# A change to a kernel

A Trainium2 kernel in raw Bass. Each change is traced through the code before it is run; then its result is given, and at the end why.

## The inputs

From the reference program:

~~~python
D_MODEL = 1024
BATCH = 1
SEQ = 1024
DEPTH = 2
N_MIXERS = 2
N_MLA = (DEPTH + 1) // 2
N_LRU = DEPTH // 2
MLA_HEADS = 8
QK_NOPE_DIM = 128
QK_ROPE_DIM = 64
V_HEAD_DIM = 128
Q_LORA_RANK = 384
KV_LORA_RANK = 256
ROPE_THETA = 10000.0
Q_BLOCK = 128
ATTN_SCALE = 1.0 / math.sqrt(QK_NOPE_DIM + QK_ROPE_DIM)
LRU_WIDTH = D_MODEL
LRU_BLOCKS = 8
LRU_BLOCK_SIZE = LRU_WIDTH // LRU_BLOCKS
CONV_WIDTH = 4
LRU_C = 8.0
FFN_HIDDEN = 4 * D_MODEL
NORM_EPS = 1e-6
kernel_name = "hybrid_mla_rglru_sandwich_trunk"
_drawn_inputs = setup_inputs
def setup_inputs(seed: int = 0) -> dict:
    key = jax.random.key(seed)
    ks = jax.random.split(key, 24)
    f32 = jnp.float32
    def nrm(k, shape, fan_in):
        return jax.random.normal(k, shape, f32) * (fan_in ** -0.5)
    def gain(k, shape):
        return 1.0 + 0.05 * jax.random.normal(k, shape, f32)
    x = jax.random.normal(ks[0], (BATCH, SEQ, D_MODEL), f32)
    positions = jnp.broadcast_to(jnp.arange(SEQ, dtype=jnp.int32), (BATCH, SEQ))
    mla_in = Q_LORA_RANK + KV_LORA_RANK + QK_ROPE_DIM
    u = jax.random.uniform(ks[14], (N_LRU, LRU_WIDTH), f32, 0.9, 0.999)
    s0 = u ** (1.0 / LRU_C)
    lam = jnp.log(s0) - jnp.log1p(-s0)
    return {
        "x": x,
        "positions": positions,
        "mix_pre_norm": gain(ks[1], (DEPTH, D_MODEL)),
        "mix_post_norm": gain(ks[2], (DEPTH, D_MODEL)),
        "ffn_pre_norm": gain(ks[3], (DEPTH, D_MODEL)),
        "ffn_post_norm": gain(ks[4], (DEPTH, D_MODEL)),
        "mla_w_in": nrm(ks[5], (N_MLA, D_MODEL, mla_in), D_MODEL),
        "mla_q_norm": gain(ks[6], (N_MLA, Q_LORA_RANK)),
        "mla_kv_norm": gain(ks[7], (N_MLA, KV_LORA_RANK)),
        "mla_w_uq": nrm(ks[8], (N_MLA, Q_LORA_RANK, MLA_HEADS * (QK_NOPE_DIM + QK_ROPE_DIM)), Q_LORA_RANK),
        "mla_w_ukv": nrm(ks[9], (N_MLA, KV_LORA_RANK, MLA_HEADS * (QK_NOPE_DIM + V_HEAD_DIM)), KV_LORA_RANK),
        "mla_w_o": nrm(ks[10], (N_MLA, MLA_HEADS * V_HEAD_DIM, D_MODEL), MLA_HEADS * V_HEAD_DIM),
        "lru_w_in": nrm(ks[11], (N_LRU, D_MODEL, 2 * LRU_WIDTH), D_MODEL),
        "lru_conv_w": nrm(ks[12], (N_LRU, CONV_WIDTH, LRU_WIDTH), CONV_WIDTH),
        "lru_conv_b": 0.01 * jax.random.normal(ks[13], (N_LRU, LRU_WIDTH), f32),
        "lru_w_a": nrm(ks[15], (N_LRU, LRU_BLOCKS, LRU_BLOCK_SIZE, LRU_BLOCK_SIZE), LRU_BLOCK_SIZE),
        "lru_b_a": 0.01 * jax.random.normal(ks[16], (N_LRU, LRU_WIDTH), f32),
        "lru_w_x": nrm(ks[17], (N_LRU, LRU_BLOCKS, LRU_BLOCK_SIZE, LRU_BLOCK_SIZE), LRU_BLOCK_SIZE),
        "lru_b_x": 0.01 * jax.random.normal(ks[18], (N_LRU, LRU_WIDTH), f32),
        "lru_lambda": lam,
        "lru_w_out": nrm(ks[19], (N_LRU, LRU_WIDTH, D_MODEL), LRU_WIDTH),
        "ffn_w_up": nrm(ks[20], (DEPTH, D_MODEL, FFN_HIDDEN), D_MODEL),
        "ffn_w_down": nrm(ks[21], (DEPTH, FFN_HIDDEN, D_MODEL), FFN_HIDDEN),
    }
def setup_inputs(seed=0):
    import zlib
    import numpy as np
    out = dict(_drawn_inputs(seed))
    spreads = {}
    factors = {'lru_conv_b': 4.212, 'lru_b_a': 63.146, 'lru_b_x': 24.706}
    for name, (base, spread) in spreads.items():
        noise = np.random.default_rng([zlib.crc32(name.encode()), seed]).standard_normal(out[name].shape)
        drawn = base * np.exp(spread * noise) if base else spread * noise
        out[name] = __import__('jax').numpy.asarray(drawn.astype(out[name].dtype))
    for name, factor in factors.items():
        out[name] = (out[name] * factor).astype(out[name].dtype)
    return out
~~~

## The kernel

This version passes the check below. Parts that the changes do not touch are left out, as marked.

~~~python
from collections import namedtuple
from contextlib import ExitStack
import numpy as np
import concourse.bass as bass
from concourse import mybir
F32 = mybir.dt.float32
F32R = mybir.dt.float32r
BF16 = mybir.dt.bfloat16
I32 = mybir.dt.int32
ACT = mybir.ActivationFunctionType
ALU = mybir.AluOpType
AX = mybir.AxisListType
P = 128
D = 1024
SEQ = 1024
TB = SEQ // P
KT = D // P
HALF = 512
# ... lines 19 to 22 left out
QK, KK = QRANK // P, KVRANK // P
# ... lines 24 to 31 left out
FFN = 4 * D
FG = 4
MLP_GROUPS = FFN // P // FG
CONV = 4
CH = D // P
# ... lines 37 to 39 left out
KB = 1024
# ... lines 41 to 43 left out
AT_W = AT_RAW + 16 * KB
def inverse_frequencies():
    return (ROPE_THETA ** (-np.arange(0, ROPE, 2) / ROPE)).astype(np.float32)
def trunk(nc, x, positions, inv_freq, gains, qkv_gain, w_in_q, w_in_kv, w_heads, w_rope, w_o,
          w_rec, w_gate, w_ax, lru_vec, w_out, w_up, w_down, out):
    base = (nc.sbuf_base + 31) // 32 * 32
    def at(name, shape, dtype, offset):
        return nc.alloc_sbuf_tensor_at(name, [P, *shape], dtype, offset=base + offset)
    with ExitStack() as ctx:
        def sems(stage, *names):
            return namedtuple(stage, names)(*(ctx.enter_context(nc.semaphore(f"{stage}_{n}")) for n in names))
        xs = [nc.dram_tensor(f"x_after_{n}", (TB, P, D), F32, kind="Internal").ap() for n in range(3)]
        ps = ctx.enter_context(nc.psum_tensor("ps", [P, 8, HALF], F32))
# ... lines 57 to 61 left out
        junk = at("junk", [D], BF16, 2048)
        stat = at("stat", [6, 6, TB], F32, 4096)
# ... lines 64 to 68 left out
        stat1 = at("stat1", [3, 2 * TB], F32, 5856)
        hth = at("hth", [KT, SEQ], F32R, AT_HT)
# ... lines 71 to 77 stand in the diff
        def three_passes(pe, dst, wh, wl, xh, xl, first, last):
            pe.matmul(dst, wh, xh, start=first, stop=False)
            pe.matmul(dst, wh, xl, start=False, stop=False)
# ... lines 81 to 120 stand in the diff
                    act.wait_ge(copies, step + 1)
                    act.activation(rows[:, step, :], psf[:, step % 2 * D:step % 2 * D + D], ACT.Copy).then_inc(E.y_ready, 1)
                act.wait_ge(E.y_ready, post(n, step + 1))
                act.wait_ge(E.ss_x, pre(min(n, 3), max(0, step - 1)) if n < 4 else pre(3, TB))
                act.wait_ge(E.ss_y, post(n, step))
                act.activation(junk[:], rows[:, step, :], ACT.Square,
                               accum_out=stat[:, 0, n, step:step + 1]).then_inc(E.ss_y, 1)
            tb = step - 1
            if 0 <= tb < TB and n < 4:
                if n > 0:
                    act.wait_ge(E.x_new, post(n, tb + 1))
                else:
                    act.wait_ge(*x_loaded(n, tb))
# ... lines 134 to 140 stand in the diff
                act.wait_ge(E.turned, pre(n, tb + 1))
                src = psf[:, 2 * D + tb % 2 * D:3 * D + tb % 2 * D].rearrange("p (f t) -> p f t", f=KT)
                act.activation(hth[:, :, tb * P:(tb + 1) * P], src, ACT.Copy).then_inc(E.ht_hi, 1)
        def end_gpsimd(pool, n, step):
            if step < TB and n > 0:
                col = slice(step, step + 1)
                pool.wait_ge(E.ss_y, post(n, step + 1))
                pool.tensor_scalar(stat[:, 1, n, col], stat[:, 0, n, col], 1.0 / D, NORM_EPS, ALU.mult, ALU.add).then_inc(E.var_y, 1)
                pool.wait_ge(E.var_y, post(n, step + 1))
                pool.tensor_tensor(stat[:, 2, n, col], stat[:, 1, n, col], power[:], ALU.pow).then_inc(E.rstd_y, 1)
# ... lines 151 to 157 stand in the diff
                if n < 4:
                    pool.wait_ge(E.ss_x, pre(n, tb + 1))
                    pool.tensor_scalar(stat[:, 4, n, col], stat[:, 3, n, col], 1.0 / D, NORM_EPS, ALU.mult, ALU.add).then_inc(E.var_x, 1)
                    pool.wait_ge(E.var_x, pre(n, tb + 1))
                    pool.tensor_tensor(stat[:, 5, n, col], stat[:, 4, n, col], power[:], ALU.pow).then_inc(E.rstd_x, 1)
        def end_vector(dve, n, step):
            tb = step - 1
            if 0 <= tb < TB and n > 0:
                if tb == 0:
# ... lines 167 to 173 stand in the diff
                    dve.wait_ge(E.gain_in, gains_loaded(n))
                if n == 0:
                    dve.wait_ge(*x_loaded(n, tb))
# ... lines 177 to 184 stand in the diff
                src = psf[:, 2 * D + tb % 2 * D:3 * D + tb % 2 * D].rearrange("p (f t) -> p f t", f=KT)
                dst = slice(tb * P, (tb + 1) * P)
                dve.tensor_tensor(htl[:, :, dst], src, f32(hth[:, :, dst]), ALU.subtract).then_inc(E.ht_lo, 1)
        def end_tensor(pe, n, tb):
            if not 0 <= tb < TB or n == 4:
                return
            pe.wait_ge(E.hn, pre(n, tb + 1))
            if tb >= 2:
                pe.wait_ge(E.ht_lo, pre(n, tb - 1))
            for f in range(KT):
                col = 2 * D + tb % 2 * D + f * P
# ... lines 196 to 202 stand in the diff
        PROJ = {n: sems(f"proj{n}", "raw_in0", "raw_in1", "raw_in2", "raw_in3", "w_hi", "w_lo", "a_hi", "a_lo", "y_done")
                for n in (1, 3)}
        def proj_loads(sp, n, w, chunks):
            q = PROJ[n]
            for k in chunks:
                if k >= 4:
                    sp.wait_ge(q.w_lo, k - 3)
                sp.dma_start(raw[:, k % 4, :], w[k]).then_inc((q.raw_in0, q.raw_in1, q.raw_in2, q.raw_in3)[k % 4], 16)
# ... lines 211 to 227 left out
        def proj_tensor(pe, n):
            q = PROJ[n]
            for step in range(STEPS):
                if step < TB:
# ... lines 232 to 234 left out
                    for k in range(KT):
# ... lines 236 to 239 left out
                        for c in range(D // HALF):
                            dst = ps[:, tb % 2 * 2 + c, :]
                            cut = slice(c * HALF, (c + 1) * HALF)
                            mm = three_passes(pe, dst, hth[:, k, blk], htl[:, k, blk], wo_h[k][:, cut], wo_l[k][:, cut],
                                              k == 0, k == KT - 1)
                    mm.then_inc(q.y_done, 1)
                end_tensor(pe, n, step - 3)
        u_h = at("u_h", [FG, SEQ], F32R, AT_W)
        u_l = at("u_l", [FG, SEQ], F32R, AT_W + 16 * KB)
        dn_h = at("dn_h", [FG, D], F32R, AT_W + 32 * KB)
        dn_l = at("dn_l", [FG, D], F32R, AT_W + 48 * KB)
        up_h = [at(f"up_h{s}", [KT, P], F32R, AT_W + (72 - 8 * s) * KB) for s in range(2)]
        up_l = [at(f"up_l{s}", [KT, P], F32R, AT_W + (76 - 8 * s) * KB) for s in range(2)]
        relu = at("relu", [2, HALF], F32, AT_W + 80 * KB)
        squared = at("squared", [2, HALF], F32, AT_W + 84 * KB)
        MLP = {n: sems(f"mlp{n}", "raw_in0", "raw_in1", "raw_in2", "raw_in3", "w_hi", "w_lo", "up_done", "relu", "sq",
# ... lines 256 to 268 stand in the diff
            def load(src, row, slot, split_before):
                sp.wait_ge(q.w_lo, split_before)
                sp.dma_start(raw[:, slot, :], src[layer, row]).then_inc(ins[slot], 16)
            def group(g, last):
                rows_ = [sp.snap(g * FG + i) for i in range(2, FG + 2)] if not isinstance(g, int) else [g * FG + i for i in range(2, FG + 2)]
                load(w_up, rows_[0], 0, 8 * g + 1)
                load(w_down, rows_[0], 1, 8 * g + 2)
                load(w_up, rows_[1], 2, 8 * g + 3)
                load(w_down, rows_[1], 3, 8 * g + 4)
# ... lines 278 to 285 left out
        def mlp_chunk(n, g, kind, i):
            slot = SLOT[kind, i % FG]
            early = (kind, i) in (("down", 0), ("down", 1))
# ... lines 289 to 291 left out
            return slot, arrived, dn_h[:, i, :], dn_l[:, i, :]
        def mlp_first_up(n, i):
            return i, 16, up_h[i][:].rearrange("p a b -> p (a b)"), up_l[i][:].rearrange("p a b -> p (a b)")
        def split_hi(act, q, chunk):
            slot, arrived, hi, lo = chunk
            act.wait_ge((q.raw_in0, q.raw_in1, q.raw_in2, q.raw_in3)[slot], arrived)
            act.activation(hi, raw[:, slot, 0:hi.shape[1]], ACT.Copy).then_inc(q.w_hi, 1)
        def split_lo(dve, q, chunk, count):
            slot, arrived, hi, lo = chunk
            dve.wait_ge(q.w_hi, count)
# ... lines 302 to 310 stand in the diff
                    act.activation(relu[:, i % 2, :], ps[:, 4 + i % 4, :], ACT.Relu).then_inc(q.relu, 1)
                    act.wait_ge(q.relu, 8 * g + i + 1)
                    act.activation(u_h[:, ft, half * HALF:(half + 1) * HALF], relu[:, i % 2, :], ACT.Square).then_inc(q.u_hi, 1)
# ... lines 314 to 333 stand in the diff
                group(g, False)
                act.wait_ge(q.down_done, 8 * g + 8)
# ... lines 336 to 344 stand in the diff
                    dve.tensor_tensor(u_l[:, ft, cut], squared[:, i % 2, :], f32(u_h[:, ft, cut]), ALU.subtract).then_inc(q.u_lo, 1)
# ... lines 346 to 368 stand in the diff
                for tb in range(TB):
                    add(g, tb, q.y_sum)
            group(MLP_GROUPS - 1, True)
            dve.wait_ge(q.y_sum, 1 + TB * (MLP_GROUPS - 1))
            for step in range(STEPS):
# ... lines 374 to 381 stand in the diff
            pool.memset(rows[:], 0.0).then_inc(q.y_sum, 1)
            def group(g):
                for i in range(2 * FG):
                    pool.wait_ge(q.relu, 8 * g + i + 1)
                    if i >= 2:
                        pool.wait_ge(q.u_lo, 8 * g + i - 1)
                    pool.tensor_tensor(squared[:, i % 2, :], relu[:, i % 2, :], relu[:, i % 2, :], ALU.mult).then_inc(q.sq, 1)
            with pool.Fori(0, MLP_GROUPS - 1) as g:
                group(g)
# ... lines 391 to 399 stand in the diff
                        pe.wait_ge(q.w_lo, 8 * g + (5 if ft == 2 else 7))
                    if i >= 4:
                        pe.wait_ge(q.relu, 8 * g + i - 3)
                    for k in range(KT):
                        mm = three_passes(pe, ps[:, 4 + i % 4, :], up_h[ft % 2][:, k, :], up_l[ft % 2][:, k, :],
                                          hth[:, k, half * HALF:(half + 1) * HALF], htl[:, k, half * HALF:(half + 1) * HALF],
                                          k == 0, k == KT - 1)
                    mm.then_inc(q.up_done, 1)
# ... lines 408 to 431 stand in the diff
                else:
                    pe.wait_ge(E.y_ready, post(n, tb - 1))
            for step in range(STEPS):
                if step < TB:
                    down(MLP_GROUPS - 1, step, last_bank_free)
                if step == 0:
                    pe.wait_ge(q.relu, 8 * MLP_GROUPS)
                end_tensor(pe, n, step - 3)
        wq_h = at("wq_h", [KT, QRANK], F32R, AT_W)
        wq_l = at("wq_l", [KT, QRANK], F32R, AT_W + 12 * KB)
# ... lines 442 to 601 left out
        def mla_in_tensor(pe):
            def turn(i):
# ... lines 604 to 607 left out
                for f in range(tiles):
                    mm = pe.transpose(ps[:, 2 + i % 2, f * P:(f + 1) * P], latent[:, i % 2, f * P:(f + 1) * P], ident[:])
# ... lines 610 to 719 left out
            def project(g, step, j, i):
                n = aux(step, j, i)
                act.wait_ge(B.projected, NPROJ * g + projections(step, j, i))
                act.activation(part_of(step, j, i)[0], aux_src(n), ACT.Copy).then_inc(B.aux_hi, 1)
# ... lines 724 to 768 left out
        def mla_vector(dve):
            def project(g, step, j, i):
                n = aux(step, j, i)
                m = proj_order.index((step, j, i))
                hi, lo = part_of(step, j, i)
                dve.wait_ge(B.aux_hi, len(proj_order) * g + m + 1)
                dve.tensor_tensor(lo, aux_src(n), f32(hi), ALU.subtract).then_inc(B.aux_free, 1)
# ... lines 776 to 786 left out
            with dve.Fori(0, GROUPS) as g:
# ... lines 788 to 818 left out
                for j in range(GH):
                    pending = None
                    for step, i in head_steps(j):
# ... lines 822 to 837 left out
                        elif step == "turn":
# ... lines 839 to 841 left out
                            half, kb, q0 = key_block(i)
# ... lines 843 to 853 left out
        def mla_tensor(pe):
# ... lines 855 to 857 left out
            def project(g, step, j, i):
                n = aux(step, j, i)
                bank_wait(g, n)
                hh, hl = hw_h[j % 2], hw_l[j % 2]
                pe.wait_ge(B.hw_lo, GH * g + j + 1)
                cut = slice(i * HALF, (i + 1) * HALF)
                if step == "q":
                    for k in range(QK):
                        w = slice(k * P, (k + 1) * P)
                        mm = three_passes(pe, aux_src(n), hh[:, w], hl[:, w], cq_h[:, k, cut], cq_l[:, k, cut], k == 0, k == QK - 1)
                elif step == "k":
                    for k in range(KK):
                        w = slice((QK + k) * P, (QK + k + 1) * P)
                        mm = three_passes(pe, aux_src(n), hh[:, w], hl[:, w], ckv_h[:, k, cut], ckv_l[:, k, cut], k == 0, k == KK - 1)
                else:
                    for t in range(4):
                        blk = slice((4 * i + t) * P, (4 * i + t + 1) * P)
                        for k in range(KK):
                            w = slice((QK + KK + k) * P, (QK + KK + k + 1) * P)
                            mm = three_passes(pe, aux_src(n)[:, t * P:(t + 1) * P], ckv_h[:, k, blk], ckv_l[:, k, blk],
                                              hh[:, w], hl[:, w], k == 0, k == KK - 1)
                mm.then_inc(B.projected, 1)
            pe.wait_ge(A.lo, 2 * TB)
            pe.wait_ge(A.k_lo, 2)
            with pe.Fori(0, GROUPS) as g:
                pe.wait_ge(B.rw_lo, g + 1)
                def rope_product(t):
                    bank_wait(g, t)
                    for b in range(2):
                        blk = slice((2 * t + b) * P, (2 * t + b + 1) * P)
                        for k in range(QK):
                            mm = three_passes(pe, aux_src(t)[:, b * 256:(b + 1) * 256], cq_h[:, k, blk], cq_l[:, k, blk],
# ... lines 890 to 892 left out
                for t in range(4):
# ... lines 894 to 896 left out
                    for b in range(2):
# ... lines 898 to 900 left out
                        for h in range(GH):
                            mm = pe.transpose(ps[:, 4 + n % 2, h * P:(h + 1) * P], qsplit[:, b, h].rearrange("p a b -> p (a b)"), ident[:])
# ... lines 903 to 906 left out
                for j in range(GH):
                    qh, ql, kh, kl = qn_h[j % 2], qn_l[j % 2], kn_h[j % 2], kn_l[j % 2]
                    pe.wait_ge(B.aux_free, AUX * g + aux("k", j, 1) + 1)
                    for step, i in head_steps(j):
                        if step in "qkv":
                            project(g, step, j + 1, i)
                        elif step == "scores":
# ... lines 914 to 917 left out
                            for c in range(i // 4 + 1):
# ... lines 919 to 923 left out
                                mm = pe.matmul(dst, qrot[:, j, blk], krot_l[:, keys], start=False, stop=c < i // 4)
                            mm = pe.matmul(ps[:, i % 2 * 2 + c, width - P:width], identr[:], maskr[:], start=False, stop=True)
                            mm.then_inc(B.scores, 1)
                        elif step == "turn":
                            half, kb, q0 = key_block(i)
# ... lines 929 to 931 left out
                            for q in range(q0 // P, 4):
                                mm = pe.transpose(ps[:, 4 + n % 2, q * P:(q + 1) * P], probs[:, q, kb * P:(kb + 1) * P], ident[:])
                            mm.then_inc(B.turned, 1)
                        else:
                            half, kb, q0 = key_block(i)
                            m = 12 * j + i
                            n = aux("out", j, half)
# ... lines 939 to 942 left out
                            mm = three_passes(pe, aux_src(n)[:, q0:HALF], v_h[:, kb, :], v_l[:, kb, :], pt_h[:, m % 2, q0:HALF],
                                              pt_l[:, m % 2, q0:HALF], kb == 0, i in (3, 11))
                            mm.then_inc(B.pv, 1)
# ... lines 946 to 953 stand in the diff
        xc_l = at("xc_l", [SEQ], F32R, AT_W + 14 * KB)
        PAD = CONV - 1
        rec = at("rec", [SEQ + 8], F32, AT_W + 18 * KB)
        o = AT_W + 23 * KB
        xc = at("xc", [SEQ], F32, o)
        gate = at("gate", [SEQ], F32, o + 4 * KB)
# ... lines 960 to 967 left out
        vec = at("vec", [CH, VEC], F32, 6304)
        tilev = at("tilev", [VEC], F32, 6624)
        dtmp = at("dtmp", [5, CH], F32, 6688)
        V_CONV_B, V_B_A, V_B_X, V_LAM, V_DECAY, V_DECAY2 = range(CONV, VEC)
# ... lines 972 to 981 stand in the diff
                sp.wait_ge(L.w_lo, 3 * n + 1)
                sp.dma_start(raw[:, 0, :], w_rec[row]).then_inc(L.raw_in0, 16)
                sp.wait_ge(L.w_lo, 3 * n + 2)
                sp.dma_start(raw[:, 1, :], w_gate[row]).then_inc(L.raw_in1, 16)
                sp.wait_ge(L.w_lo, 3 * n + 3)
                sp.dma_start(raw[:, 2, 0:2 * P], w_ax[row]).then_inc(L.raw_in2, 16)
        LRU_WEIGHTS = {"rec": (0, rec_h, rec_l), "gate": (1, gw_h, gw_l), "ax": (2, ax_h, ax_l)}
        def lru_split_hi(act, n, which):
            slot, hi, lo = LRU_WEIGHTS[which]
            act.wait_ge((L.raw_in0, L.raw_in1, L.raw_in2)[slot], 16 * n + 16)
            act.activation(flat(hi), raw[:, slot, 0:flat(hi).shape[1]], ACT.Copy).then_inc(L.w_hi, 1)
        def lru_split_lo(dve, n, which):
            slot, hi, lo = LRU_WEIGHTS[which]
            dve.wait_ge(L.w_hi, 3 * n + slot + 1)
            dve.tensor_tensor(flat(lo), raw[:, slot, 0:flat(hi).shape[1]], f32(flat(hi)), ALU.subtract).then_inc(L.w_lo, 1)
        BANKS_REC, BANKS_GATE, BANKS_R, BANKS_I = 0, 2, 4, 6
        def pair(b):
            return psf[:, b * HALF:b * HALF + D]
        def tile_vec(k):
            return tilev[:, k:k + 1]
        def lru_scalar(act):
            act.wait_ge(L.vec_in, 16)
# ... lines 1004 to 1010 stand in the diff
                act.activation(rec[:, PAD:PAD + SEQ], pair(BANKS_REC), ACT.Copy).then_inc(L.rec_copied, 1)
                if not last:
                    lru_split_hi(act, n + 1, "rec")
                act.wait_ge(L.conv, CONV * n + CONV)
                act.activation(xc_h[:], xc[:], ACT.Copy).then_inc(L.xc_hi, 1)
                act.wait_ge(L.gate_done, n + 1)
                act.activation(gate[:], pair(BANKS_GATE), ACT.Gelu_apprx_tanh).then_inc(L.gated, 1)
                if not last:
                    lru_split_hi(act, n + 1, "gate")
                act.wait_ge(L.ax_done, n + 1)
                act.activation(rgate[:], pair(BANKS_R), ACT.Sigmoid, bias=tile_vec(V_B_A)).then_inc(L.sigmoid, 1)
                act.activation(igate[:], pair(BANKS_I), ACT.Sigmoid, bias=tile_vec(V_B_X)).then_inc(L.sigmoid, 1)
                act.wait_ge(L.sigmoid, 2 * n + 1)
                act.activation(tanh[:], rgate[:], ACT.Tanh, scale=tile_vec(V_DECAY)).then_inc(L.tanh, 1)
                act.activation(winv[:], rgate[:], ACT.Exp, scale=tile_vec(V_DECAY2)).then_inc(L.estimate, 1)
                act.wait_ge(L.tanh, n + 1)
                act.activation(root[:], tanh[:], ACT.Sqrt, scale=4.0).then_inc(L.root, 1)
                if not last:
                    lru_split_hi(act, n + 1, "ax")
# ... lines 1030 to 1032 left out
        def lru_setup_vector(dve):
# ... lines 1034 to 1046 left out
            for k in range(15, 1, -2):
                after(dve.scalar_tensor_tensor(out=p, in0=p, scalar=1.0 / k, in1=s2, op0=ALU.add, op1=ALU.mult))
            after(dve.scalar_tensor_tensor(out=p, in0=p, scalar=1.0, in1=s, op0=ALU.add, op1=ALU.mult))
            after(dve.tensor_scalar(s, vec[:, :, V_LAM], -1.0, 0.0, ALU.mult, ALU.max))
            after(dve.scalar_tensor_tensor(out=p, in0=p, scalar=2.0, in1=s, op0=ALU.mult, op1=ALU.add))
            after(dve.tensor_scalar(vec[:, :, V_DECAY], p, LRU_C / 2, None, ALU.mult))
            after(dve.tensor_scalar(vec[:, :, V_DECAY2], p, -LRU_C, None, ALU.mult))
# ... lines 1054 to 1060 stand in the diff
                dve.tensor_copy(tilev[:], vec_flat[:, bass.ds(n * VEC, VEC)] if not last else vec_flat[:, n * VEC:(n + 1) * VEC]).then_inc(L.tile_vec, 1)
                dve.wait_ge(L.tile_vec, n + 1)
                dve.wait_ge(L.rec_copied, n + 1)
                dve.tensor_scalar(xc[:], rec[:, PAD:PAD + SEQ], tile_vec(CONV - 1), tile_vec(V_CONV_B), ALU.mult, ALU.add).then_inc(L.conv, 1)
                for k in range(CONV - 1):
                    dve.wait_ge(L.conv, CONV * n + k + 1)
                    dve.scalar_tensor_tensor(out=xc[:], in0=rec[:, k:k + SEQ], scalar=tile_vec(k), in1=xc[:], op0=ALU.mult,
                                             op1=ALU.add).then_inc(L.conv, 1)
# ... lines 1069 to 1099 left out
        def lru_gpsimd(pool):
            pool.wait_ge(MLP[2].down_done, TB * MLP_GROUPS)
            pool.memset(rec[:, 0:PAD], 0.0).then_inc(L.padded, 1)
            def tile(n):
                pool.wait_ge(L.sigmoid, 2 * n + 2)
                pool.tensor_tensor(igate[:], igate[:], xc[:], ALU.mult).then_inc(L.ix, 1)
                pool.wait_ge(L.u, n + 1)
                pool.wait_ge(L.ix, n + 1)
                pool.tensor_tensor(bgate[:], bgate[:], igate[:], ALU.mult).then_inc(L.b, 1)
# ... lines 1109 to 1126 stand in the diff
                    for half in range(2):
# ... lines 1128 to 1136 stand in the diff
        def _(sp):
# ... lines 1138 to 1169 stand in the diff
            end_loads(sp, 4)
            end_sync(sp, 4)
        @block.scalar
        def _(act):
# ... lines 1174 to 1181 left out
            mla_in_scalar(act)
            mla_scalar(act)
# ... lines 1184 to 1202 stand in the diff
        @block.vector
        def _(dve):
# ... lines 1205 to 1209 left out
            mla_in_vector(dve)
            mla_vector(dve)
# ... lines 1212 to 1227 stand in the diff
            pool.memset(mask[:], 0.0).then_inc(C.zeroed, 1)
            pool.memset(power[:], -0.5).then_inc(C.power, 1)
# ... lines 1230 to 1262 left out
def packed(inputs):
# ... lines 1264 to 1275 left out
    ax = np.stack([f("lru_w_a")[0], f("lru_w_x")[0]], axis=2).reshape(CH, P, 2 * P)
    vec = np.concatenate([f("lru_conv_w")[0], f("lru_conv_b"), f("lru_b_a"), f("lru_b_x"), f("lru_lambda")])
    gains = np.stack([f(k)[layer] for layer in range(2)
                      for k in ("mix_pre_norm", "mix_post_norm", "ffn_pre_norm", "ffn_post_norm")])
    up = f("ffn_w_up").reshape(2, KT, P, FFN // P, P).transpose(0, 3, 2, 1, 4).reshape(2, FFN // P, P, KT * P)
# ... lines 1281 to 1309 left out
~~~

## The check

Each version is built for the chip and then run in the instruction-level simulator with its race detector on. The run must end, and the outputs must be finite and agree with the reference within bounds. A version can fail by a data race, a semaphore race, a deadlock, NaN or inf, wrong values, a read of memory that it has not written, or a refusal by the build. The simulator fills memory that was never written with NaN and refuses most reads of bytes that still belong to an earlier tile.

## Change 1, to the kernel above

~~~diff
--- before.py
+++ after.py
@@ -71,7 +71,8 @@
         htl = at("htl", [KT, SEQ], F32R, AT_HT + 32 * KB)
         raw = at("raw", [4, D], F32, AT_RAW)
         rows = at("rows", [TB, D], F32, AT_S)
-        gain = at("gain", [2, D], F32, AT_W + 64 * KB)
+        gain0 = at("gain0", [D], F32, AT_W + 64 * KB)
+        GAIN = 2
         xt = at("xt", [2, D], F32, AT_W + 80 * KB)
         def f32(ap):
             return ap.bitcast(F32)
@@ -81,40 +82,49 @@
             return pe.matmul(dst, wl, xh, start=False, stop=last)
         E = sems("end", "x_in0", "x_in1", "gain_in", "y_ready", "ss_y", "var_y", "rstd_y", "scaled", "x_new", "ss_x", "var_x",
                  "rstd_x", "hn", "turned", "ht_hi", "ht_lo", "x_out0", "x_out1")
+        X_IN = sems("input", *(f"block{tb}" for tb in range(TB)))
         def pre(n, k):
             return TB * n + k
         def post(n, k):
             return TB * (n - 1) + k
         def x_loaded(n, tb):
-            return (E.x_in0, E.x_in1)[tb % 2], 16 * (TB // 2 * n + tb // 2 + 1)
+            if n == 0:
+                return X_IN[tb], 16
+            return (E.x_in0, E.x_in1)[tb % 2], 16 * (TB // 2 * (n - 1) + tb // 2 + 1)
         def x_stored(n, tb):
             return (E.x_out0, E.x_out1)[tb % 2], 16 * (TB // 2 * (n - 1) + tb // 2 + 1)
+        def x_block(n, tb):
+            return rows[:, tb, :] if n == 0 else xt[:, tb % 2, :]
         def gains_loaded(n):
             return 16 * (2 * n + 1 if n < 4 else 2 * n)
         x_src = [x, x, *xs]
         x_dst = [None, *xs, out]
         def end_loads(sp, n):
-            if n > 0:
-                sp.dma_start(gain[:, 0, :], gains[2 * n - 1:2 * n, :].partition_broadcast(P)).then_inc(E.gain_in, 16)
+            if n == 0:
+                sp.dma_start(rows[:, 0, :], x_src[0][0]).then_inc(x_loaded(0, 0)[0], 16)
+                sp.dma_start(gain0[:], gains[0:1, :].partition_broadcast(P)).then_inc(E.gain_in, 16)
+                for tb in range(1, TB):
+                    sp.dma_start(rows[:, tb, :], x_src[0][tb]).then_inc(x_loaded(0, tb)[0], 16)
+                return
+            sp.dma_start(raw[:, GAIN, :], gains[2 * n - 1:2 * n, :].partition_broadcast(P)).then_inc(E.gain_in, 16)
             if n < 4:
-                sp.dma_start(gain[:, 1, :], gains[2 * n:2 * n + 1, :].partition_broadcast(P)).then_inc(E.gain_in, 16)
+                sp.dma_start(raw[:, GAIN + 1, :], gains[2 * n:2 * n + 1, :].partition_broadcast(P)).then_inc(E.gain_in, 16)
             sp.dma_start(xt[:, 0, :], x_src[n][0]).then_inc(E.x_in0, 16)
             sp.dma_start(xt[:, 1, :], x_src[n][1]).then_inc(E.x_in1, 16)
         def end_sync(sp, n):
             for tb in range(TB):
-                x_in, x_out = (E.x_in0, E.x_out0) if tb % 2 == 0 else (E.x_in1, E.x_out1)
-                if n > 0:
-                    sp.wait_ge(E.x_new, post(n, tb + 1))
-                    sp.dma_start(x_dst[n][tb], xt[:, tb % 2, :]).then_inc(x_out, 16)
+                sp.wait_ge(E.x_new, post(n, tb + 1))
+                sp.dma_start(x_dst[n][tb], xt[:, tb % 2, :]).then_inc(x_stored(n, tb)[0], 16)
                 if tb + 2 < TB:
-                    if n > 0:
-                        sp.wait_ge(*x_stored(n, tb))
+                    sp.wait_ge(*x_stored(n, tb))
                     if n < 4:
                         sp.wait_ge(E.hn, pre(n, tb + 1))
-                    sp.dma_start(xt[:, tb % 2, :], x_src[n][tb + 2]).then_inc(x_in, 16)
-            if n > 0:
-                sp.wait_ge(*x_stored(n, TB - 2))
-                sp.wait_ge(*x_stored(n, TB - 1))
+                    sp.dma_start(xt[:, tb % 2, :], x_src[n][tb + 2]).then_inc(x_loaded(n, tb + 2)[0], 16)
+            sp.wait_ge(*x_stored(n, TB - 2))
+            sp.wait_ge(*x_stored(n, TB - 1))
+            if n < 4:
+                sp.wait_ge(E.hn, pre(n, TB))
+        DVE_SUMS = 6
         def end_scalar(act, n, step, copies):
             if step < TB and n > 0:
                 if copies:
@@ -134,7 +144,7 @@
                 act.wait_ge(E.ss_x, pre(n, tb))
                 if n > 0:
                     act.wait_ge(E.ss_y, post(n, min(step + 1, TB)))
-                act.activation(junk[:], xt[:, tb % 2, :], ACT.Square,
+                act.activation(junk[:], x_block(n, tb), ACT.Square,
                                accum_out=stat[:, 3, n, tb:tb + 1]).then_inc(E.ss_x, 1)
             tb = step - 3
             if 0 <= tb < TB and n < 4:
@@ -151,7 +161,7 @@
             tb = step - 1
             if 0 <= tb < TB:
                 col = slice(tb, tb + 1)
-                if n > 0:
+                if 0 < n and tb < DVE_SUMS:
                     pool.wait_ge(*x_loaded(n, tb))
                     pool.wait_ge(E.scaled, post(n, tb + 1))
                     pool.tensor_tensor(xt[:, tb % 2, :], xt[:, tb % 2, :], rows[:, tb, :], ALU.add).then_inc(E.x_new, 1)
@@ -167,7 +177,12 @@
                     dve.wait_ge(E.gain_in, gains_loaded(n))
                 dve.wait_ge(E.rstd_y, post(n, tb + 1))
                 dve.scalar_tensor_tensor(out=rows[:, tb, :], in0=rows[:, tb, :], scalar=stat[:, 2, n, tb:tb + 1],
-                                         in1=gain[:, 0, :], op0=ALU.mult, op1=ALU.mult).then_inc(E.scaled, 1)
+                                         in1=raw[:, GAIN, :], op0=ALU.mult, op1=ALU.mult).then_inc(E.scaled, 1)
+                if tb >= DVE_SUMS:
+                    dve.wait_ge(*x_loaded(n, tb))
+                    dve.wait_ge(E.scaled, post(n, tb + 1))
+                    dve.wait_ge(E.x_new, post(n, tb))
+                    dve.tensor_tensor(xt[:, tb % 2, :], xt[:, tb % 2, :], rows[:, tb, :], ALU.add).then_inc(E.x_new, 1)
             tb = step - 2
             if 0 <= tb < TB and n < 4:
                 if n == 0 and tb == 0:
@@ -177,8 +192,8 @@
                 else:
                     dve.wait_ge(E.x_new, post(n, tb + 1))
                 dve.wait_ge(E.rstd_x, pre(n, tb + 1))
-                dve.scalar_tensor_tensor(out=rows[:, tb, :], in0=xt[:, tb % 2, :], scalar=stat[:, 5, n, tb:tb + 1],
-                                         in1=gain[:, 1, :], op0=ALU.mult, op1=ALU.mult).then_inc(E.hn, 1)
+                dve.scalar_tensor_tensor(out=rows[:, tb, :], in0=x_block(n, tb), scalar=stat[:, 5, n, tb:tb + 1],
+                                         in1=gain0[:] if n == 0 else raw[:, GAIN + 1, :], op0=ALU.mult, op1=ALU.mult).then_inc(E.hn, 1)
             tb = step - 3
             if 0 <= tb < TB and n < 4:
                 dve.wait_ge(E.ht_hi, pre(n, tb + 1))
@@ -196,7 +211,7 @@
                 mm = pe.transpose(psf[:, col:col + P], rows[:, tb, f * P:(f + 1) * P], ident[:])
             mm.then_inc(E.turned, 1)
         STEPS = TB + 3
-        EARLY = 6
+        EARLY = (5, 7)
         aT = at("aT", [KT * SEQ], F32, AT_S)
         wo_h = [at(f"wo_h{k}", [D], F32R, AT_W + 8 * KB * k) for k in range(KT)]
         wo_l = [at(f"wo_l{k}", [D], F32R, AT_W + 8 * KB * k + 4 * KB) for k in range(KT)]
@@ -256,13 +271,16 @@
                        "u_hi", "u_lo", "down_done", "y_sum") for n in (2, 4)}
         SLOT = {("up", 0): 0, ("up", 1): 1, ("down", 0): 2, ("down", 1): 3,
                 ("up", 2): 0, ("down", 2): 1, ("up", 3): 2, ("down", 3): 3}
-        def mlp_loads_first(sp, n, layer):
+        def mlp_loads_first(sp, n, layer, kinds):
             q = MLP[n]
-            sp.dma_start(raw[:, 0, :], w_up[layer, 0]).then_inc(q.raw_in0, 16)
-            sp.dma_start(raw[:, 1, :], w_up[layer, 1]).then_inc(q.raw_in1, 16)
-            sp.dma_start(raw[:, 2, :], w_down[layer, 0]).then_inc(q.raw_in2, 16)
-            sp.dma_start(raw[:, 3, :], w_down[layer, 1]).then_inc(q.raw_in3, 16)
+            if "up" in kinds:
+                sp.dma_start(raw[:, 0, :], w_up[layer, 0]).then_inc(q.raw_in0, 16)
+                sp.dma_start(raw[:, 1, :], w_up[layer, 1]).then_inc(q.raw_in1, 16)
+            if "down" in kinds:
+                sp.dma_start(raw[:, 2, :], w_down[layer, 0]).then_inc(q.raw_in2, 16)
+                sp.dma_start(raw[:, 3, :], w_down[layer, 1]).then_inc(q.raw_in3, 16)
         SPLITS = [("down", 0), ("down", 1), ("up", 2), ("down", 2), ("up", 3), ("down", 3), ("up", 4), ("up", 5)]
+        UP_ORDER = [(0, 0), (1, 0), (0, 1), (1, 1), (2, 0), (2, 1), (3, 0), (3, 1)]
         def mlp_sync(sp, n, layer):
             q = MLP[n]
             ins = (q.raw_in0, q.raw_in1, q.raw_in2, q.raw_in3)
@@ -302,9 +320,9 @@
             dve.tensor_tensor(lo, raw[:, slot, 0:hi.shape[1]], f32(hi), ALU.subtract).then_inc(q.w_lo, 1)
         def mlp_scalar(act, n):
             q = MLP[n]
-            def evacuate(g, ft):
-                for half in range(2):
-                    i = 2 * ft + half
+            def evacuate(g, *numbers):
+                for i in numbers:
+                    ft, half = UP_ORDER[i]
                     act.wait_ge(q.up_done, 8 * g + i + 1)
                     if i >= 2:
                         act.wait_ge(q.sq, 8 * g + i - 1)
@@ -314,20 +332,18 @@
             def group(g, last):
                 split_hi(act, q, mlp_chunk(n, g, *SPLITS[0]))
                 split_hi(act, q, mlp_chunk(n, g, *SPLITS[1]))
-                evacuate(g, 0)
+                evacuate(g, 0, 1, 2)
                 split_hi(act, q, mlp_chunk(n, g, *SPLITS[2]))
                 split_hi(act, q, mlp_chunk(n, g, *SPLITS[3]))
-                evacuate(g, 1)
+                evacuate(g, 3)
                 split_hi(act, q, mlp_chunk(n, g, *SPLITS[4]))
                 split_hi(act, q, mlp_chunk(n, g, *SPLITS[5]))
-                evacuate(g, 2)
+                evacuate(g, 4, 5)
                 if not last:
                     split_hi(act, q, mlp_chunk(n, g, *SPLITS[6]))
-                evacuate(g, 3)
+                evacuate(g, 6, 7)
                 if not last:
                     split_hi(act, q, mlp_chunk(n, g, *SPLITS[7]))
-            act.wait_ge(E.hn, pre(n - 1, TB))
-            split_hi(act, q, mlp_first_up(n, 1))
             act.wait_ge(*x_stored(n - 1, TB - 2))
             act.wait_ge(*x_stored(n - 1, TB - 1))
             with act.Fori(0, MLP_GROUPS - 1) as g:
@@ -336,9 +352,9 @@
             group(MLP_GROUPS - 1, True)
         def mlp_vector(dve, n, early):
             q = MLP[n]
-            def evacuate(g, ft):
-                for half in range(2):
-                    i = 2 * ft + half
+            def evacuate(g, *numbers):
+                for i in numbers:
+                    ft, half = UP_ORDER[i]
                     cut = slice(half * HALF, (half + 1) * HALF)
                     dve.wait_ge(q.sq, 8 * g + i + 1)
                     dve.wait_ge(q.u_hi, 8 * g + i + 1)
@@ -346,23 +362,22 @@
             def group(g, last):
                 split_lo(dve, q, mlp_chunk(n, g, *SPLITS[0]), 8 * g + 3)
                 split_lo(dve, q, mlp_chunk(n, g, *SPLITS[1]), 8 * g + 4)
-                evacuate(g, 0)
+                evacuate(g, 0, 1, 2)
                 split_lo(dve, q, mlp_chunk(n, g, *SPLITS[2]), 8 * g + 5)
                 split_lo(dve, q, mlp_chunk(n, g, *SPLITS[3]), 8 * g + 6)
-                evacuate(g, 1)
+                evacuate(g, 3)
                 split_lo(dve, q, mlp_chunk(n, g, *SPLITS[4]), 8 * g + 7)
                 split_lo(dve, q, mlp_chunk(n, g, *SPLITS[5]), 8 * g + 8)
-                evacuate(g, 2)
+                evacuate(g, 4, 5)
                 if not last:
                     split_lo(dve, q, mlp_chunk(n, g, *SPLITS[6]), 8 * g + 9)
-                evacuate(g, 3)
+                evacuate(g, 6, 7)
                 if not last:
                     split_lo(dve, q, mlp_chunk(n, g, *SPLITS[7]), 8 * g + 10)
             def add(g, tb, signal):
                 dve.wait_ge(q.down_done, 8 * g + tb + 1)
                 ins = dve.tensor_tensor(rows[:, tb, :], psf[:, tb % 2 * D:tb % 2 * D + D], rows[:, tb, :], ALU.add)
                 ins.then_inc(signal, 1)
-            split_lo(dve, q, mlp_first_up(n, 1), 2)
             dve.wait_ge(q.y_sum, 1)
             with dve.Fori(0, MLP_GROUPS - 1) as g:
                 group(g, False)
@@ -374,8 +389,8 @@
                 if step < TB:
                     add(MLP_GROUPS - 1, step, E.y_ready)
                 end_vector(dve, n, step)
-                if step == EARLY:
-                    early()
+                if step in EARLY:
+                    early(EARLY.index(step))
         def mlp_gpsimd(pool, n):
             q = MLP[n]
             pool.wait_ge(E.turned, pre(n - 1, TB))
@@ -391,9 +406,10 @@
             group(MLP_GROUPS - 1)
         def mlp_tensor(pe, n):
             q = MLP[n]
-            def up(g, order):
-                for ft, half in order:
-                    i = 2 * ft + half
+            def up(g):
+                for i, (ft, half) in enumerate(UP_ORDER):
+                    if i in (0, 2):
+                        pe.wait_ge(E.ht_lo, pre(n - 1, TB - 1 + half))
                     if ft < 2:
                         pe.wait_ge(q.w_lo, 8 * g + 1 + ft if isinstance(g, int) and g == 0 else 8 * g + ft + 1)
                     else:
@@ -408,24 +424,23 @@
             def down(g, tb, bank_free):
                 blk = slice(tb * P, (tb + 1) * P)
                 if tb == 0:
-                    pe.wait_ge(q.u_lo, 8 * g + 8)
                     pe.wait_ge(q.w_lo, 8 * g + 8)
                 bank_free(tb)
                 for ft in range(FG):
+                    if tb == 0:
+                        pe.wait_ge(q.u_lo, 8 * g + UP_ORDER.index((ft, 1)) + 1)
                     for c in range(D // HALF):
                         cut = slice(c * HALF, (c + 1) * HALF)
                         mm = three_passes(pe, ps[:, tb % 2 * 2 + c, :], u_h[:, ft, blk], u_l[:, ft, blk],
                                           dn_h[:, ft, cut], dn_l[:, ft, cut], ft == 0, ft == FG - 1)
                 mm.then_inc(q.down_done, 1)
-            order = [(ft, half) for ft in range(FG) for half in range(2)]
-            pe.wait_ge(E.ht_lo, pre(n - 1, TB))
             with pe.Fori(0, MLP_GROUPS - 1) as g:
-                up(g, order)
+                up(g)
                 def bank_free(tb):
                     pe.wait_ge(q.y_sum, 8 * g + tb if tb >= 2 else 8 * g + 1)
                 for tb in range(TB):
                     down(g, tb, bank_free)
-            up(MLP_GROUPS - 1, order)
+            up(MLP_GROUPS - 1)
             def last_bank_free(tb):
                 if tb < 2:
                     pe.wait_ge(q.y_sum, 1 + TB * (MLP_GROUPS - 1))
@@ -946,8 +961,8 @@
                 pe.wait_ge(B.aux_free, AUX * g + AUX)
         rec_h = at("rec_h", [KT, P], F32R, AT_W + 72 * KB)
         rec_l = at("rec_l", [KT, P], F32R, AT_W + 76 * KB)
-        gw_h = at("gw_h", [KT, P], F32R, AT_W)
-        gw_l = at("gw_l", [KT, P], F32R, AT_W + 4 * KB)
+        gw_h = at("gw_h", [KT, P], F32R, AT_W + 64 * KB)
+        gw_l = at("gw_l", [KT, P], F32R, AT_W + 68 * KB)
         ax_h = at("ax_h", [2, P], F32R, AT_W + 8 * KB)
         ax_l = at("ax_l", [2, P], F32R, AT_W + 9 * KB)
         xc_h = at("xc_h", [SEQ], F32R, AT_W + 10 * KB)
@@ -972,10 +987,13 @@
         L = sems("lru", "vec_in", "raw_in0", "raw_in1", "raw_in2", "w_hi", "w_lo", "setup", "padded", "tile_vec", "rec_done", "gate_done",
                  "ax_done", "rec_copied", "gated", "conv", "xc_hi", "xc_lo", "sigmoid", "tanh", "estimate", "root", "inv", "decay", "u",
                  "ix", "b", "scan", "out")
-        def lru_loads_first(sp):
-            sp.dma_start(raw[:, 0, :], w_rec[0]).then_inc(L.raw_in0, 16)
-            sp.dma_start(raw[:, 1, :], w_gate[0]).then_inc(L.raw_in1, 16)
-            sp.dma_start(raw[:, 2, 0:2 * P], w_ax[0]).then_inc(L.raw_in2, 16)
+        def lru_loads_first(sp, kinds):
+            if "rec" in kinds:
+                sp.dma_start(raw[:, 0, :], w_rec[0]).then_inc(L.raw_in0, 16)
+            if "gate" in kinds:
+                sp.dma_start(raw[:, 1, :], w_gate[0]).then_inc(L.raw_in1, 16)
+            if "ax" in kinds:
+                sp.dma_start(raw[:, 2, 0:2 * P], w_ax[0]).then_inc(L.raw_in2, 16)
         def lru_sync(sp):
             with sp.Fori(0, CH - 1) as n:
                 row = sp.snap(n + 1)
@@ -1004,7 +1022,6 @@
             act.activation(dtmp[:, 0, :], vec[:, :, V_LAM], ACT.Abs).then_inc(L.setup, 1)
             act.wait_ge(L.setup, 1)
             act.activation(dtmp[:, 1, :], dtmp[:, 0, :], ACT.Exp, scale=-1.0).then_inc(L.setup, 1)
-            lru_split_hi(act, 0, "gate")
             lru_split_hi(act, 0, "ax")
             def tile(n, last):
                 act.wait_ge(L.rec_done, n + 1)
@@ -1054,7 +1071,6 @@
         vec_flat = vec[:].rearrange("p a b -> p (a b)")
         def lru_vector(dve):
             lru_setup_vector(dve)
-            lru_split_lo(dve, 0, "gate")
             lru_split_lo(dve, 0, "ax")
             dve.wait_ge(L.padded, 1)
             def tile(n, last):
@@ -1109,18 +1125,18 @@
             with pool.Fori(0, CH) as n:
                 tile(n)
         def lru_tensor(pe):
-            def project(n, which, banks, done):
+            def project(n, which, halves):
                 slot, wh, wl = LRU_WEIGHTS[which]
+                banks, done = ((BANKS_REC, L.rec_done), (BANKS_GATE, L.gate_done))[slot]
                 pe.wait_ge(L.w_lo, 3 * n + slot + 1)
-                for half in range(2):
+                for half in halves:
                     cut = slice(half * HALF, (half + 1) * HALF)
                     for k in range(KT):
                         mm = three_passes(pe, ps[:, banks + half, :], wh[:, k, :], wl[:, k, :], hth[:, k, cut], htl[:, k, cut],
                                           k == 0, k == KT - 1)
-                mm.then_inc(done, 1)
-            def tile(n):
-                project(n, "rec", BANKS_REC, L.rec_done)
-                project(n, "gate", BANKS_GATE, L.gate_done)
+                if 1 in halves:
+                    mm.then_inc(done, 1)
+            def gates(n):
                 pe.wait_ge(L.w_lo, 3 * n + 3)
                 pe.wait_ge(L.xc_lo, n + 1)
                 for g, banks in ((0, BANKS_R), (1, BANKS_I)):
@@ -1128,9 +1144,17 @@
                         cut = slice(half * HALF, (half + 1) * HALF)
                         mm = three_passes(pe, ps[:, banks + half, :], ax_h[:, g, :], ax_l[:, g, :], xc_h[:, cut], xc_l[:, cut], True, True)
                 mm.then_inc(L.ax_done, 1)
+            pe.wait_ge(E.ht_lo, pre(2, TB // 2))
+            project(0, "rec", (0,))
+            project(0, "gate", (0,))
             pe.wait_ge(E.ht_lo, pre(2, TB))
-            with pe.Fori(0, CH) as n:
-                tile(n)
+            project(0, "rec", (1,))
+            project(0, "gate", (1,))
+            gates(0)
+            with pe.Fori(1, CH) as n:
+                project(n, "rec", (0, 1))
+                project(n, "gate", (0, 1))
+                gates(n)
         C = sems("const", "zeroed", "ident", "mask", "power", "rounded")
         block = ctx.enter_context(nc.Block())
         @block.sync
@@ -1138,32 +1162,34 @@
             end_loads(sp, 0)
             mla_in_small(sp)
             mla_in_loads(sp, range(4))
-            end_sync(sp, 0)
             mla_in_loads(sp, range(4, 6))
             sp.dma_start(vec[:, :, 0:VEC_IN], lru_vec).then_inc(L.vec_in, 16)
             mla_loads(sp)
             sp.wait_ge(B.hw_lo, HEADS)
             sp.wait_ge(B.pv, PVS * GROUPS)
             proj_loads(sp, 1, w_o, range(2))
-            end_loads(sp, 1)
             proj_loads(sp, 1, w_o, range(2, KT))
             sp.wait_ge(PROJ[1].w_lo, KT)
-            mlp_loads_first(sp, 2, 0)
+            end_loads(sp, 1)
+            mlp_loads_first(sp, 2, 0, ("up",))
             end_sync(sp, 1)
+            mlp_loads_first(sp, 2, 0, ("down",))
             mlp_sync(sp, 2, 0)
             sp.wait_ge(MLP[2].w_lo, 8 * MLP_GROUPS)
             sp.wait_ge(MLP[2].u_lo, 8 * MLP_GROUPS)
             end_loads(sp, 2)
-            lru_loads_first(sp)
+            lru_loads_first(sp, ("rec", "gate"))
             end_sync(sp, 2)
+            lru_loads_first(sp, ("ax",))
             lru_sync(sp)
             sp.wait_ge(L.w_lo, 3 * CH)
             proj_loads(sp, 3, w_out, range(4))
-            end_loads(sp, 3)
             proj_loads(sp, 3, w_out, range(4, KT))
             sp.wait_ge(PROJ[3].w_lo, KT)
-            mlp_loads_first(sp, 4, 1)
+            end_loads(sp, 3)
+            mlp_loads_first(sp, 4, 1, ("up",))
             end_sync(sp, 3)
+            mlp_loads_first(sp, 4, 1, ("down",))
             mlp_sync(sp, 4, 1)
             sp.wait_ge(MLP[4].w_lo, 8 * MLP_GROUPS)
             sp.wait_ge(MLP[4].u_lo, 8 * MLP_GROUPS)
@@ -1184,19 +1210,19 @@
             proj_scalar(act, 1, B.pv, PVS * GROUPS, B.aux_free, AUX * GROUPS)
             for step in range(STEPS):
                 end_scalar(act, 1, step, PROJ[1].y_done)
-                if step == EARLY:
-                    split_hi(act, MLP[2], mlp_first_up(2, 0))
+                if step in EARLY:
+                    split_hi(act, MLP[2], mlp_first_up(2, EARLY.index(step)))
             mlp_scalar(act, 2)
             for step in range(STEPS):
                 end_scalar(act, 2, step, None)
-                if step == EARLY:
-                    lru_split_hi(act, 0, "rec")
+                if step in EARLY:
+                    lru_split_hi(act, 0, ("rec", "gate")[EARLY.index(step)])
             lru_scalar(act)
             proj_scalar(act, 3, L.out, CH, L.out, CH)
             for step in range(STEPS):
                 end_scalar(act, 3, step, PROJ[3].y_done)
-                if step == EARLY:
-                    split_hi(act, MLP[4], mlp_first_up(4, 0))
+                if step in EARLY:
+                    split_hi(act, MLP[4], mlp_first_up(4, EARLY.index(step)))
             mlp_scalar(act, 4)
             for step in range(STEPS):
                 end_scalar(act, 4, step, None)
@@ -1212,16 +1238,16 @@
             proj_vector(dve, 1)
             for step in range(STEPS):
                 end_vector(dve, 1, step)
-                if step == EARLY:
-                    split_lo(dve, MLP[2], mlp_first_up(2, 0), 1)
-            mlp_vector(dve, 2, lambda: lru_split_lo(dve, 0, "rec"))
+                if step in EARLY:
+                    split_lo(dve, MLP[2], mlp_first_up(2, EARLY.index(step)), EARLY.index(step) + 1)
+            mlp_vector(dve, 2, lambda i: lru_split_lo(dve, 0, ("rec", "gate")[i]))
             lru_vector(dve)
             proj_vector(dve, 3)
             for step in range(STEPS):
                 end_vector(dve, 3, step)
-                if step == EARLY:
-                    split_lo(dve, MLP[4], mlp_first_up(4, 0), 1)
-            mlp_vector(dve, 4, lambda: None)
+                if step in EARLY:
+                    split_lo(dve, MLP[4], mlp_first_up(4, EARLY.index(step)), EARLY.index(step) + 1)
+            mlp_vector(dve, 4, lambda i: None)
         @block.gpsimd
         def _(pool):
             pool.memset(ident[:], 0.0).then_inc(C.zeroed, 1)
~~~

### Trace

1. Hunks in diff order.
- `gain` (AT_W+64..72 KB) becomes `gain0` (64..68 KB) for n = 0; later gains go to `raw` slots 2 and 3.
- `X_IN`, `x_loaded`, `x_block`, `end_loads`, `end_sync`: n = 0 loads x straight into `rows`; SP gains a final `E.hn` wait.
- `end_scalar`, `end_vector`, `end_gpsimd`: `x_block`; DVE takes the sums of blocks 6 and 7.
- `EARLY = (5, 7)`: two early weight splits.
- MLP: loads split by kind; `UP_ORDER`; evacuation numbering; per-`ft` `u_lo` waits; two-stage `ht_lo` waits; the scalar `E.hn` wait removed.
- LRU: `gw_h`/`gw_l` move to 64..72 KB; gate splits move to step 7; tile 0 of the tensor program is peeled.
- SP program: reordered, `end_sync(sp, 0)` removed; callers adapted.

2. n = 0 input. Who writes `rows` before its first read? `sp.dma_start(rows[:, tb, :], ...)` increments `X_IN[tb]` by 16. ACT waits on `x_loaded(0, tb)` before Square and DVE waits on the same before `scalar_tensor_tensor`. Each block has its own semaphore, so the Trainium skill's warning about two in-flight DMAs filling one count does not apply. DVE overwrites its input in place, same address element for element. ACT's read precedes it: `ss_x`, then pool's `rstd_x`, then DVE's `wait_ge(E.rstd_x, pre(0, tb+1))`. Closed.

3. `x_in0`/`x_in1` now start at n = 1. Block 0 of n = 1 expects 16*(0+0+1) = 16, block 6 expects 64; n = 2 block 0 expects 80. Increments are four per parity per phase. Agrees. `gain_in`: 1 load at n = 0, two each for n = 1..3, one at n = 4: 16, 48, 80, 112, 128, equal to `gains_loaded`.

4. Can a gain load overwrite a weight still in `raw` 2 or 3? At n = 1 and 3, `end_loads` follows `wait_ge(PROJ[n].w_lo, KT)`; every low split has then read `raw`, after the high split through `w_hi`. At n = 2 and 4 it follows `MLP.w_lo` 8*8 = 64: two early splits, 7*8 in the loop, 6 in the last group, total 64. In the other direction, the down loads and the `ax` load come after `end_sync`, which ends in `sp.wait_ge(E.hn, pre(n, TB))`. The last `scaled` precedes that through `x_new`. The n = 3 projection loads follow it too. Closed by the new wait.

5. DVE sums. At tb = 6, n = 1, DVE waits `x_loaded` 64 on `x_in0`, `scaled` 7, `x_new` 6, then increments to 7; tb = 7 waits 7 and makes 8. Pool's increments 1..6 are ordered before by the `x_new` wait. Pool's first increment for n = 2 waits on `scaled` 9, which DVE issues after its own. No count has two unordered sources.
Is there a cycle with SP? Load 6 needs `x_stored(1, 4)` and `hn` 5. DVE makes `hn` 5 at step 6, while the wait is at step 7. Load 7 needs `hn` 6, made at step 7 after sum 6, and is waited for at step 8. ACT's `x_new` 7 wait at step 7 is met before DVE reaches its `ht_hi` 5 wait in that step. No cycle.

6. Early splits. Up 0 and up 1 loads are issued before `end_sync`, unblocked. `up_h1`/`up_l1` lie at 64..72 KB; `wo_l[7]` ends at 56+4+4 = 64 KB. No overlap. `split_lo` counts are 1 and 2; the loop's `8*g+3` continues from there.

7. The removed `act.wait_ge(E.hn, pre(n-1, TB))`: `relu` (80..84 KB) overlays `xt`, which DVE reads for `hn`. Does anything still order them? The first relu is after `split_hi(... SPLITS[0])`, which waits on `raw_in2`; that load is issued after SP's final `hn` wait and after both `x_stored`. `squared` follows `q.relu`. The same chain orders `dn_h` against the projection weights. Closed.

8. MLP order on PE. i = 0, 1 are half 0 in banks 4, 5, after `ht_lo` 7: block 6 used banks 4, 5 and has been read by both `ht_hi` and `ht_lo`. Half 0 needs blocks 0..3. i = 2 uses bank 6 after `ht_lo` 8, covering block 7's banks 6, 7 and half 1. i = 4 reuses bank 4 after relu 8g+1.
`up_h[0]` is overwritten by up 2 only after `evacuate(g, 0, 1, 2)`, and number 2 is (0, 1), its last use. Up 3 follows number 3 = (1, 1). Up 4 follows numbers 4, 5 and up 5 follows 6, 7. PE's `w_lo` waits of 8g+5 and 8g+7 match positions of up 2 and up 3 in `SPLITS`.

9. Down waits. `UP_ORDER.index((ft, 1)) + 1` gives 3, 4, 6, 8. Number 2 done implies (0, 0) done; number 3 implies (1, 0). ft = 3 still requires all 8, so the next group's banks are clear. The circle PE up 4 → `w_lo` 8g+5 → ACT split up 2 → `up_done` 8g+3 opens at PE i = 2, which needs no later split. Pool's i = 2 needs only `u_lo` 8g+1, made by DVE's number 0. No deadlock.

10. Gate weights at 64..72 KB: at step 7 of n = 2 ACT has already waited for the last `up_done`, so PE's reads of `up_h1` are over; `dn_l` ends at 64 KB. Do LRU vectors, partly left out, reach 64? Formerly `end_loads(sp, 3)` wrote the gains there after only `L.w_lo` 3*CH, while the last LRU tile could still run, and that version passed; this is evidence that the area is free. `ax_h` at 8 KB overlays `u_h`; its split waits for `raw_in2`, loaded after `hn` TB, after all down matmuls. Split order rec, gate, ax keeps 3n+slot+1.

11. Peeled tile 0. `ht_lo` pre(2, 4) covers half 0. Banks 0 and 2 were last read by DVE's down adds; PE has already passed `hn` pre(2, 8) in its last `end_tensor`, which follows `y_ready` 8. Half 1 and the gates (banks 4..7) follow `ht_lo` pre(2, 8). `rec_done` and `gate_done` increment once per tile, in the half-1 call. Each bank is its own accumulation group, so by the Trainium skill's PSUM page a first matmul clears only its own 2 KiB bank. `pe.Fori(1, CH)` gives `3*n+slot+1` from 4 on, as before.

12. Left-out lines: the first mixer's buffers decide whether `gain0` at 64..68 KB is free during n = 0, and whether later loads relied on SP's old `hn` 6 wait. That wait never covered `hn` 7 and 8, so it could not alone have protected `rows` or the gain. The printed lines show no conflict. Eight more semaphores join the kernel; the printed groups stay under the 256 on the core, of which some are reserved.

13. Nothing found survives. The riskiest new access is the down-weight load into `raw` 2 and 3 over the gains, with relu over `xt` behind it. `sp.wait_ge(E.hn, pre(n, TB))` closes it. The residual doubt is `gain0` against unseen buffers. The forecast is a pass.

Verdict before the run: it passes the check (chance of passing: 86 in 100).

### Result

The version passed the check.

## Why change 1 passed

A near version failed with a data race:

~~~text
PsumBankConflict: PSUM bank conflict (core 0): PE WRITE(ps) and the earlier Activation READ(ps) both use PSUM bank 4, partitions 0-31, and nothing orders them: the earlier instruction is Activation instruction #335 and engine PE is only synchronized with Activation instructions through #334.
Prior Instruction I-1506 : ACT Activation wait:S[end_turned]>=15 out=[dt.float32r@hth_61_set+768:[[8192, 128], [1024, 8], [1, 128]]] in=[dt.float32@ps_set+2048:[[4096, 128], [1, 1024]], 0, 1, 0] func=ActivationFunctionType.Copy  update:S[end_ht_hi]++1
[cut]
~~~

From that version to this one:

~~~diff
--- before.py
+++ after.py
@@ -410,5 +410,5 @@
                 for i, (ft, half) in enumerate(UP_ORDER):
                     if i in (0, 2):
-                        pe.wait_ge(E.ht_lo, pre(n - 1, TB // 2 * (half + 1)))
+                        pe.wait_ge(E.ht_lo, pre(n - 1, TB - 1 + half))
                     if ft < 2:
                         pe.wait_ge(q.w_lo, 8 * g + 1 + ft if isinstance(g, int) and g == 0 else 8 * g + ft + 1)
~~~

The delicate place is the removal of the single `pe.wait_ge(E.ht_lo, pre(n - 1, TB))` before the MLP. Two needs now rest on the waits inside `up`. For data, half 0 reads only blocks 0 to 3 of `hth` and `htl`. For banks, the transposes of even blocks fill banks 4 and 5 and odd blocks 6 and 7, the banks that `ps[:, 4 + i % 4, :]` writes.

The near version waited for `TB // 2 * (half + 1)`: enough for half 0's data, not for its bank. At n - 1 = 1 that is 12, weaker than the 14 already awaited in the last `end_tensor`. The message's ACT copy waits `end_turned` >= 15, writes `hth` from column 768 and reads bank 4: block 6. The PE write is likely the first up matmul.

`pre(n - 1, TB - 1 + half)` gives 15 before i = 0 and 16 before i = 2. DVE increments `ht_lo` after waiting for `ht_hi` of that block, so 15 covers both readers of banks 4 and 5, and 16 those of 6 and 7. The code and message settle this. The Trainium skill's PSUM page agrees that two engines in one bank and quadrant must be ordered.

On a chip. No chip run of this version is shown, and a pass in the simulator leaves that open.

The trace in hindsight. The forecast was right. Step 8 decided it: "after `ht_lo` 7: block 6 used banks 4, 5 and has been read by both `ht_hi` and `ht_lo`". That is the near version's fault, closed by the line that differs. The last step ranked the `raw` slots and `relu` over `xt` as riskiest, which the near run did not test.

Step 10 inferred from the earlier version that 64 to 72 KB is free of LRU vectors, and step 12 left `gain0` against unseen buffers open; both rest on left-out lines. The pass settles both for the simulator.

To carry over. When a wait on a whole phase is split so that matmuls start on the first half of their data, check separately which PSUM banks those matmuls overwrite and who read them last: the block that frees the bank can come later than the last block of the data.
